# A change to a kernel

A Trainium2 kernel in raw Bass. Each change is traced through the code before it is run; then its result is given, and at the end why.

## The inputs

From the reference program:

~~~python
D_MODEL = 1024
BATCH = 1
SEQ = 2048
DEPTH = 1
CTX_LEN = 256
GRID_W = 64
D_MIX = D_MODEL
CHUNK = 128
EPS = 1e-6
RET_HEADS = 4
RET_WIDTH = D_MIX // 2
RET_DK = RET_WIDTH // RET_HEADS
RET_DV = RET_WIDTH // RET_HEADS
ROPE_BASE = 10000.0
SSD_WIDTH = D_MIX - RET_WIDTH
SSD_HEADDIM = 64
SSD_HEADS = SSD_WIDTH // SSD_HEADDIM
SSD_GROUPS = 2
SSD_HPG = SSD_HEADS // SSD_GROUPS
SSD_STATE = 128
SSD_CONV = 5
SSD_CONV_CH = SSD_WIDTH + 2 * SSD_GROUPS * SSD_STATE
D_PROJ = 4 * RET_WIDTH + SSD_WIDTH + SSD_CONV_CH + 2 * SSD_HEADS
MOE_GROUPS = 4
EXPERTS_PER_GROUP = 8
N_EXPERTS = MOE_GROUPS * EXPERTS_PER_GROUP
TOP_K = 2
D_EXPERT = D_MODEL // 2
MOE_BLOCK = 128
kernel_name = "hybrid_retention_ssd_hmoe_prefix_dit"
~~~

The reference program's inputs, by name, type and shape:

~~~text
x: float32 [1, 2048, 1024]
c: float32 [1, 1024]
ctx: float32 [1, 256, 1024]
c_ctx: float32 [1024]
w_mod: float32 [1, 1024, 6144]
b_mod: float32 [1, 6144]
norm_pre_mix: float32 [1, 1024]
norm_post_mix: float32 [1, 1024]
norm_pre_ffn: float32 [1, 1024]
norm_post_ffn: float32 [1, 1024]
w_in: float32 [1, 1024, 3600]
w_out: float32 [1, 1024, 1024]
ret_decay_f: float32 [1, 4]
ret_decay_b: float32 [1, 4]
ret_gn_w: float32 [1, 512]
ssd_conv_w: float32 [1, 5, 1024]
ssd_conv_b: float32 [1, 1024]
ssd_dt_bias_f: float32 [1, 8]
ssd_dt_bias_b: float32 [1, 8]
ssd_a_log_f: float32 [1, 8]
ssd_a_log_b: float32 [1, 8]
ssd_d: float32 [1, 8]
ssd_norm_w: float32 [1, 512]
moe_w_rg: float32 [1, 1024, 4]
moe_b_rg: float32 [1, 4]
moe_w_re: float32 [1, 4, 1024, 8]
moe_b_re: float32 [1, 4, 8]
moe_w_gate: float32 [1, 32, 1024, 512]
moe_w_up: float32 [1, 32, 1024, 512]
moe_w_down: float32 [1, 32, 512, 1024]
~~~

## The kernel

This version passes the check below. Parts that the changes do not touch are left out, as marked.

~~~python
import math
from contextlib import ExitStack
import numpy as np
import concourse.bass as bass
from concourse import mybir
F32 = mybir.dt.float32
I32 = mybir.dt.int32
F32R = mybir.dt.float32r
U32 = mybir.dt.uint32
ALU = mybir.AluOpType
ACT = mybir.ActivationFunctionType
AX = mybir.AxisListType.X
P = 128
D = 1024
KD = D // P
SEQ = 2048
CTX = 256
NT = (SEQ + CTX) // P
NCT = CTX // P
NL = SEQ // P
RH = 4
RW = 512
SH = 8
# ... lines 24 to 41 left out
    def __init__(self, sem, per=1, credit=0):
        self.sem, self.per, self.credit = sem, per, credit
    def at(self, turn, n=None):
        return turn * self.per + (self.credit + (self.per if n is None else n))
class Landing:
    def __init__(self, sems, dmas=1, credit=0):
        self.sems, self.dmas, self.credit = sems, dmas, credit
    def sem(self, slot):
        return self.sems[slot]
    def at(self, use):
        return use * (16 * self.dmas) + (16 * self.dmas + self.credit)
class Kit:
# ... lines 54 to 60 left out
    def counter(self, name, per=1, credit=0):
        return Counter(self.semaphore(name), per, credit)
    def landing(self, name, slots=1, dmas=1, credit=0):
        return Landing([self.semaphore(f"{name}{s}") for s in range(slots)], dmas, credit)
# ... lines 65 to 68 left out
    def sb(self, name, shape, dt=F32, stack=None, side="left"):
        return (stack or self.keep).enter_context(self.nc.sbuf_tensor(name, shape, dt, side=side))
    def at(self, name, shape, offset, dt=F32):
        return self.nc.alloc_sbuf_tensor_at(name, shape, dt, offset=offset)
    def places(self, offset):
        taken = [-(-offset // 32) * 32]
        def place(name, shape, dt=F32):
            here = taken[0]
            taken[0] += -(-4 * math.prod(shape[1:]) // 32) * 32
            return self.at(name, shape, here, dt)
# ... lines 79 to 96 left out
        "dd": kit.sb("dd", [P, NT, 4, SH], stack=st, side="right"),
# ... lines 98 to 104 left out
        "tri": kit.sb("tri", [P, 5, P], side="right"),
# ... lines 106 to 118 left out
def tile_of(dram, t, lo=None, hi=None):
# ... lines 120 to 126 left out
def front(nc, kit, io, g, dram):
    NGR = NT // 2
    LAST_TURN = NGR - 1
    NB = 6
    EXT = 2 * P + 6
    OUT = 2 * P + 2
    NS = NT * SH
# ... lines 134 to 164 left out
    with ExitStack() as st:
# ... lines 166 to 182 left out
        place = kit.places(nc.sbuf_top)
# ... lines 184 to 190 left out
        place = kit.places(g["w_high_at"])
        chb = place("ch", [P, NCH, EXT])
        zt = place("z_out", [P, 2, 512])
        rel = place("rel", [P, 4, P])
        cw = place("cw", [P, CONV, NCH])
        cb = place("cb", [P, NCH])
        bias = place("dt_bias", [P, 2, SH])
        alog = place("a_log", [P, 2, SH])
        lg = place("lg", [P, 2, RH])
        dec = place("ret_decay", [P, 2, RH])
        relk = place("relk", [P, 2])
        dtc = kit.at("dt_rows", [32, NT * P], g["w_low_at"])
        place = kit.places(g["w_low_at"])
# ... lines 204 to 214 stand in the diff
        c_in = kit.landing("c_in", dmas=2)
        ident_in = kit.landing("ident_in")
        cols_in = kit.landing("mod_columns_in", dmas=2)
# ... lines 218 to 222 left out
        spread = kit.counter("c_spread", 2)
# ... lines 224 to 231 left out
        qk_out = kit.landing("qk_out", 2)
        vg_out = kit.landing("vg_out", 2)
# ... lines 234 to 241 left out
        rows_in = kit.landing("mod_rows_in", dmas=2)
# ... lines 243 to 264 left out
        msum = kit.counter("mod_sum_ready")
        fin = kit.counter("mod_row_ready", 2)
# ... lines 267 to 273 stand in the diff
            e = edve if by_dve(p, o) else eact[p]
            eng.wait_ge(e.sem, LEFT[p][t, o])
# ... lines 276 to 287 left out
        def _(sp):
            xsrc = io["x"].rearrange("o (t p) d -> (o t) p d", p=P)
            wsrc = io["w_in"].rearrange("o (k p) f -> p (o k) f", p=P)
            def load_x(t):
                for j in range(2):
                    if t:
                        sp.wait_ge(xTd.sem, xTd.at(t - 1, j + 1))
                    src = xsrc[(t - 1) * 2 + j] if t else io["ctx"][0, j * P:(j + 1) * P, :]
                    sp.dma_start(xt[:, j], src).then_inc(x_in.sem(j), 16)
# ... lines 297 to 325 left out
            def store_qk(t):
                lo = 512 if is_ctx(0, t) else 0
                for j in range(2):
                    left(sp, 0, t, 2 + j)
                    sp.dma_start(dram["tok"][t * 2 + j, :, lo:1024], tok[:, j, lo:1024]).then_inc(qk_out.sem(j), 16)
            def store_vg(t):
                hi = 3 * 512 if is_ctx(0, t) else 4 * 512
                for j in range(2):
                    left(sp, 0, t, (4 if is_ctx(0, t) else 6) + j)
                    sp.dma_start(dram["tok"][t * 2 + j, :, 1024:hi], tok[:, j, 1024:hi]).then_inc(vg_out.sem(j), 16)
# ... lines 336 to 390 left out
            for n, d in enumerate("fb"):
                sp.dma_start(bias[:, n], io[f"ssd_dt_bias_{d}"].to_broadcast([P, SH])).then_inc(one, 16)
                sp.dma_start(alog[:, n], io[f"ssd_a_log_{d}"].to_broadcast([P, SH])).then_inc(one, 16)
                sp.dma_start(dec[:, n], io[f"ret_decay_{d}"].to_broadcast([P, RH])).then_inc(one, 16)
# ... lines 395 to 397 left out
            sp.dma_start(g["tri"][:], io["tri"]).then_inc(one, 16)
            sp.dma_start(g["wn"][:, 0:4], io["ret_gn_w"].rearrange("o (k p) -> p (o k)", p=P), allow_slow_non_contiguous=True).then_inc(one, 16)
            sp.dma_start(g["wn"][:, 4:8], io["ssd_norm_w"].rearrange("o (k p) -> p (o k)", p=P), allow_slow_non_contiguous=True).then_inc(one, 16)
            for j in range(2):
                sp.wait_ge(qk_out.sem(j), qk_out.at(LAST_TURN))
                sp.wait_ge(vg_out.sem(j), vg_out.at(LAST_TURN))
# ... lines 404 to 420 left out
            def load_rows(n):
                if n:
                    sp.wait_ge(fin.sem, fin.at(n - 1))
                else:
# ... lines 425 to 430 stand in the diff
                if u and u < LAST_TURN:
# ... lines 432 to 437 left out
                if not is_ctx(1, u):
# ... lines 439 to 446 stand in the diff
                    n = u // 2 - 1
# ... lines 448 to 451 left out
                sp.wait_ge(z_out.sem(j), z_out.at(LAST_TURN - 1))
# ... lines 453 to 458 stand in the diff
            for count, at in EPS_OF.items():
# ... lines 460 to 466 left out
                    rstd_root(nc, g, pool, eps_added, t, j + 1, stat[:, j, 1:2], stat[:, j, 0:1], D).then_inc(rstd.sem, 1)
# ... lines 468 to 473 stand in the diff
                act.wait_ge(x_in.sem(j), x_in.at(t))
# ... lines 475 to 479 left out
            def modulate(t, j):
# ... lines 481 to 487 left out
                for k in range(KD):
                    m = nc.scalar.activation(hraw[:, k], xT[:, k], ACT.Identity,
                                             bias=g["cols"][:, 0, k, c:c + 1], scale=g["cols"][:, 1, k, c:c + 1])
# ... lines 491 to 498 left out
            def evacuate(t, o):
# ... lines 500 to 505 left out
                else:
                    if t:
                        act.wait_ge(vg_out.sem(j), vg_out.at(t - 1))
# ... lines 509 to 559 left out
            def take(t, b):
# ... lines 561 to 572 left out
                for c in (2 * b, 2 * b + 1):
                    nc.scalar.activation(v[:, c], chb[:, c, 0:OUT], ACT.Identity, bias=cb[:, c:c + 1], scale=cw[:, 0, c:c + 1]).then_inc(firsts.sem, 1)
            for t in range(NGR):
# ... lines 576 to 583 left out
                if t == 0:
# ... lines 585 to 587 left out
                    nc.scalar.activation(dt_r[:], dt_z[:], ACT.Exp, scale=-1.0).then_inc(dact.sem, 1)
                    act.wait_ge(small_in.sem(0), small_in.at(0))
# ... lines 590 to 596 stand in the diff
                    m.then_inc(tabs.sem, 1)
                    act.wait_ge(dstep.sem, 21)
                    nc.scalar.activation(g["DT"][:], g["DT"][:], ACT.Exp)
                    for h in range(RH):
                        nc.scalar.activation(g["Dq"][:, 0, h], rel[:, 2], ACT.Exp, scale=lg[:, 0, h:h + 1])
                        nc.scalar.activation(g["Dq"][:, 1, h], rel[:, 3], ACT.Exp, scale=lg[:, 1, h:h + 1])
                    for d in range(2):
                        nc.scalar.activation(g["Dk"][:, d], lg[:, d], ACT.Exp, scale=relk[:, d:d + 1])
                        nc.scalar.activation(g["Dtot"][:, d], lg[:, d], ACT.Exp, scale=float(P)).then_inc(tabs.sem, 1)
# ... lines 606 to 611 left out
        def _(pe):
# ... lines 613 to 632 left out
            def products(p, s, o):
                c, j = OUTS[p][o]
                bank = acc[:, o % NB]
# ... lines 636 to 656 left out
            pe.wait_ge(spread.sem, spread.at(0))
# ... lines 658 to 682 left out
            def dt_turn():
# ... lines 684 to 686 left out
                for t in range(NT):
                    m = nc.tensor.matmul(two[:, 0, t * 16:(t + 1) * 16], dtc[:, t * P:(t + 1) * P], halves[:], start=True, stop=True)
                m.then_inc(dtt.sem, 1)
            def dt_sums():
                pe.wait_ge(small_in.sem(0), small_in.at(0))
                pe.wait_ge(dstep.sem, 15)
                for d, tris in enumerate(((0, 1, 4), (2, 3, 4))):
# ... lines 694 to 705 stand in the diff
            for t in range(NGR):
                s = (NGR + t) % 2
                pe.wait_ge(h_in.sem(s), h_in.at(t // 2))
                for o in made(1, t):
                    free(1, t, o)
                    products(1, s, o).then_inc(ready[1].sem, 1)
                    if o == 1 and t == 0:
# ... lines 713 to 718 stand in the diff
        def _(dve):
            V = nc.vector
# ... lines 721 to 723 left out
            def low_h(t, j):
# ... lines 725 to 728 left out
                V.tensor_tensor(to, hraw[:], high_.bitcast(F32), ALU.subtract).then_inc(hTl.sem, 1)
            def low(n):
                whole, high_, low_ = piece(n)
                dve.wait_ge(whs.sem, n + 1)
                V.tensor_tensor(low_, whole, high_.bitcast(F32), ALU.subtract).then_inc(wls.sem, 1)
            products = [0]
            def turned(t, o):
# ... lines 736 to 743 left out
                if t:
                    dve.wait_ge(qk_out.sem(j), qk_out.at(t - 1))
# ... lines 746 to 757 left out
            def low_first(n):
                c, ks = FIRST[n]
                dve.wait_ge(fhs.sem, n + 1)
                V.tensor_tensor(wl[:, PLACE[c], ks], w_first[:, n % RING], wh[:, PLACE[c], ks].bitcast(F32), ALU.subtract).then_inc(fls.sem, 1)
# ... lines 762 to 765 left out
            for n in range(2):
                V.tensor_copy(both[:, :, n * 64:(n + 1) * 64], g["csil"][:, n, :, None].to_broadcast([P, KD, 64])).then_inc(spread.sem, 1)
# ... lines 768 to 780 left out
            for n in range(2):
                V.tensor_tensor(g["cols"][:, n], turned_cols[:, n], bcol[:, n, :, None].to_broadcast([P, KD, 2]), ALU.add).then_inc(cols.sem, 1)
# ... lines 783 to 815 left out
            def part_sum(m):
# ... lines 817 to 819 left out
                if k == 0:
# ... lines 821 to 824 left out
                    else:
                        left(dve, 0, LAST_TURN, 7)
                        for j in range(2):
                            dve.wait_ge(qk_out.sem(j), qk_out.at(LAST_TURN))
                            dve.wait_ge(vg_out.sem(j), vg_out.at(LAST_TURN))
# ... lines 830 to 833 left out
            def finish(n):
                dve.wait_ge(msum.sem, n + 1)
                dve.wait_ge(rows_in.sem(0), rows_in.at(n))
# ... lines 837 to 850 left out
            def steps_and_decays():
                dve.wait_ge(small_in.sem(0), small_in.at(0))
                dve.wait_ge(dtt.sem, dtt.at(0))
                step(V.tensor_tensor(dt_y[:], two[:, 0, 0:NT * 16].rearrange("p (t d h) -> p t d h", t=NT, d=2), bias[:].unsqueeze(1).to_broadcast([P, NT, 2, SH]), ALU.add))
# ... lines 855 to 867 left out
                V.scalar_tensor_tensor(out=dt_dt[:], in0=dt_r[:], scalar=2.0, in1=dt_y[:], op0=ALU.mult, op1=ALU.add).then_inc(tabs.sem, 1)
                dve.wait_ge(tabs.sem, 1)
                step(V.tensor_tensor(da[:].rearrange("p d t h -> p t d h"), dt_dt[:], alog[:].unsqueeze(1).to_broadcast([P, NT, 2, SH]), ALU.mult))
# ... lines 871 to 877 stand in the diff
                for h in range(RH):
                    last = V.scalar_tensor_tensor(out=g["DT"][:, h], in0=rel[:, 0], scalar=lg[:, 0, h:h + 1], in1=g["DT"][:, h], op0=ALU.mult, op1=ALU.add)
# ... lines 880 to 889 stand in the diff
                        if k == 1:
# ... lines 891 to 902 left out
            for t in range(NGR):
                if t == 0:
                    steps_and_decays()
                for b in range(4):
                    if t < LAST_TURN:
# ... lines 908 to 913 stand in the diff
def u_start(tile):
    return CONTEXT_AT if isinstance(tile, int) and tile < NCT else LATENT_AT
def heads(v, n):
    return v.unsqueeze(2).to_broadcast([P, v.shape[1], n])
def tile_row(t4, t, k):
    return t4[:, bass.ds(t, 1), k, :].rearrange("p o h -> p (o h)")
def states(nc, kit, io, g, dram):
    TURNS = NT + NCT
    with ExitStack() as st:
# ... lines 923 to 927 left out
        sb = kit.sb("s_sb", [P, 2, 2, 512], stack=st)
# ... lines 929 to 937 left out
        kds = kit.counter("s_k_decayed", 1, credit=4)
        xws = kit.counter("s_x_weighted", 1, credit=2)
        dec_r = kit.counter("s_ret_decayed")
        dec = kit.counter("s_ssd_decayed")
        ups = kit.counter("s_update_ready", 1, credit=4)
        news = kit.counter("s_state_ready", 2, credit=4)
        zero = kit.counter("s_zero")
# ... lines 945 to 954 left out
        def _(sp):
            def load(t, ring, use, s, tile, back, state, stored):
                n = ring[1]
                sp.wait_ge(ups.sem, ups.at(t - 4))
                sp.wait_ge(kds.sem, kds.at(t - 4))
                sp.dma_start(kv[:, n], tile_of(dram["tok"], tile, 512, 3 * 512)).then_inc(kv_in.sem(n), 16)
                sp.wait_ge(turned.sem, turned.at(t - 4))
                sp.dma_start(uc[:, n], dram["u"][0:6, :, bass.ds(tile * P + u_start(tile), P)].rearrange("c p t -> p c t")).then_inc(u_in.sem(n), 16)
            turns(sp, load)
        @block.gpsimd
        def _(pool):
            pool.sem_inc(kds.sem, kds.credit)
            nc.gpsimd.memset(sb[:, 0], 0.0)
            nc.gpsimd.memset(g["sf"][:, 0], 0.0).then_inc(zero.sem, 1)
            pool.wait_ge(zero.sem, zero.at(0))
            def body(t, ring, use, s, tile, back, state, stored):
                pool.wait_ge(kv_in.sem(ring[1]), kv_in.at(ring[0]))
                pool.wait_ge(ups.sem, ups.at(t - 2))
                nc.gpsimd.tensor_tensor(kd[:, s].rearrange("p (h e) -> p h e", h=RH), kv[:, ring[1], 0:512].rearrange("p (h e) -> p h e", h=RH),
                                                heads(g["Dk"][:, int(back)], P), ALU.mult).then_inc(kds.sem, 1)
                pool.wait_ge(news.sem, news.at(t - 1, 1))
                nc.gpsimd.tensor_tensor(sd[:, 1].rearrange("p (h e) -> p h e", h=SH), state[:, s, 1].rearrange("p (h e) -> p h e", h=SH),
                                                heads(tile_row(g["E"], tile, 5 if back else 2), SP_), ALU.mult).then_inc(dec.sem, 1)
            turns(pool, body)
        @block.tensor
        def _(pe):
            pe.sem_inc(turned.sem, turned.credit)
            pe.sem_inc(ups.sem, ups.credit)
            def body(t, ring, use, s, tile, back, state, stored):
# ... lines 984 to 992 left out
                pe.wait_ge(kds.sem, kds.at(t))
# ... lines 994 to 1011 left out
                    act.dma_start(tile_of(dram["sb"], tile), state[:, s].rearrange("p a b -> p (a b)")).then_inc(s_out.sem(s), 16)
# ... lines 1013 to 1016 left out
        def _(dve):
            dve.sem_inc(xws.sem, xws.credit)
            dve.sem_inc(news.sem, news.credit)
            def body(t, ring, use, s, tile, back, state, stored):
                dve.wait_ge(turned.sem, turned.at(t, 1))
                dve.wait_ge(ups.sem, ups.at(t - 2))
                nc.vector.tensor_tensor(xw[:, s].rearrange("p (h e) -> p h e", h=SH), xT[:, s].rearrange("p (h e) -> p h e", h=SH),
                                                heads(tile_row(g["E"], tile, 4 if back else 1), SP_), ALU.mult).then_inc(xws.sem, 1)
                dve.wait_ge(zero.sem, zero.at(0))
                dve.wait_ge(news.sem, news.at(t - 1))
                nc.vector.tensor_tensor(sd[:, 0].rearrange("p (h e) -> p h e", h=RH), state[:, s, 0].rearrange("p (h e) -> p h e", h=RH),
                                                heads(g["Dtot"][:, int(back)], P), ALU.mult).then_inc(dec_r.sem, 1)
                dve.wait_ge(dec_r.sem, dec_r.at(t))
                dve.wait_ge(dec.sem, dec.at(t))
                dve.wait_ge(ups.sem, ups.at(t))
                if stored:
                    dve.wait_ge(s_out.sem(1 - s), s_out.at(use - 1 if s else use - 2))
# ... lines 1034 to 1036 left out
def mixing(nc, kit, io, g, dram):
    with ExitStack() as st:
# ... lines 1039 to 1043 left out
        sb = kit.sb("m_sb", [P, 2, 2, 512], stack=st)
        qk = kit.sb("m_qk", [P, 2, 512], stack=st)
        qd = kit.sb("m_qd", [P, 2, 512], stack=st)
        xs = kit.sb("m_xs", [P, 512], stack=st)
# ... lines 1048 to 1054 stand in the diff
        sd = kit.sb("m_sd", [P, 2, 512], stack=st)
        t1 = kit.sb("m_t1", [P, 512], stack=st)
# ... lines 1057 to 1065 left out
        bank = kit.ps("m_bank", [P, 8, 512], st)
        qk_in = kit.landing("m_qk_in", 2)
        d_in = kit.landing("m_skip_in", dmas=2)
# ... lines 1069 to 1071 left out
        sb_in = kit.landing("m_sb_in", 2)
        y_out = kit.landing("m_y_out", 2, credit=16)
# ... lines 1074 to 1083 stand in the diff
        gate = kit.counter("m_decays_gated", 2, credit=2)
        yret = kit.counter("m_y_ret", 1, credit=1)
        yssd = kit.counter("m_y_ssd", 2, credit=2)
        upr = kit.counter("m_ret_update_ready", 1, credit=1)
        ups = kit.counter("m_ssd_update_ready", 1, credit=1)
        dec = kit.counter("m_state_decayed", 2, credit=2)
# ... lines 1090 to 1095 left out
        ysum = kit.counter("m_ssd_summed", 4, credit=4)
        ssq = kit.counter("m_ssd_ssq", 1, credit=1)
        ssd_gated = kit.counter("m_ssd_gated", 1, credit=1)
        ret_gated = kit.counter("m_ret_gated", 1, credit=1)
        yssdn = kit.counter("m_ssd_normed", 1, credit=1)
        w_out_in = kit.landing("w_out_in", dmas=KD)
        mod_in = kit.landing("m_mod_in")
# ... lines 1103 to 1111 stand in the diff
            with eng.Fori(0, NL // 2 - 1) as i:
                for s in range(2):
# ... lines 1114 to 1118 left out
        def by(v, n):
            return v.rearrange("p (h e) -> p h e", h=n)
        @block.sync
        def _(sp):
            for s in range(2):
                sp.sem_inc(y_out.sem(s), y_out.credit)
            def load(t, use, s, tile):
# ... lines 1126 to 1131 stand in the diff
                sp.wait_ge(ssd_gated.sem, ssd_gated.at(t - 2))
                sp.wait_ge(ret_gated.sem, ret_gated.at(t - 2))
# ... lines 1134 to 1139 stand in the diff
            def issue_tok(s, tile):
                sp.dma_start(tok[:, s], tile_of(dram["tok"], tile, 2 * 512, 5 * 512)).then_inc(tok_in.sem(s), 16)
            for half in range(2):
                sp.dma_start(dcol[half * 64:half * 64 + 64, :], io["ssd_d"].rearrange("o (c h) -> o h c", h=2)[:, half].to_broadcast([64, 4]), allow_slow_non_contiguous=True).then_inc(d_in.sem(0), 16)
# ... lines 1144 to 1163 stand in the diff
                sp.wait_ge(y_out.sem(s), y_out.at(0))
                sp.dma_start(g["r_y"][:, s], tile_of(dram["y"], s + NCT)).then_inc(first_in.sem(0), 16)
# ... lines 1166 to 1186 stand in the diff
                if there(t):
                    pool.wait_ge(yrs.sem, yrs.at(t, 2))
                    pool.wait_ge(y_out.sem(s), y_out.at(use - 1))
                    pool.wait_ge(tok_in.sem(s), tok_in.at(use))
                    nc.gpsimd.tensor_tensor(yc[:, s, 0:512], yr[:], tok[:, s, 512:1024], ALU.mult).then_inc(ret_gated.sem, 1)
                    pool.wait_ge(ysum.sem, ysum.at(t, 4))
                    pool.wait_ge(yssdn.sem, yssdn.at(t - 1))
                    nc.gpsimd.tensor_tensor(t1[:], t3[:], tok[:, s, 1024:1536], ALU.mult).then_inc(ssd_gated.sem, 1)
                    pool.wait_ge(ssq.sem, ssq.at(t))
                    rstd_root(nc, g, pool, eps_added, t, 2, rs[:, 5:6], rs[:, 4:5], 512).then_inc(rstd.sem, 1)
                if there(t + 1):
                    pool.wait_ge(news.sem, news.at(t))
                    nc.gpsimd.tensor_tensor(by(sd[:, 0], RH), by(g["sf"][:, 1 - s, 0], RH), heads(g["Dtot"][:, 0], P), ALU.mult).then_inc(dec.sem, 1)
                    nc.gpsimd.tensor_tensor(by(sd[:, 1], SH), by(g["sf"][:, 1 - s, 1], SH), heads(tile_row(g["E"], t + (1 + NCT), 2), SP_), ALU.mult).then_inc(dec.sem, 1)
            turns(pool, body)
        @block.tensor
        def _(pe):
# ... lines 1204 to 1215 left out
            def body(t, use, s):
                n, nuse = 1 - s, use + s
                if there(t):
                    pe.wait_ge(sTs.sem, sTs.at(t))
                    pe.wait_ge(qdec.sem, qdec.at(t))
                    pe.wait_ge(sb_in.sem(s), sb_in.at(use))
                    pe.wait_ge(tok_in.sem(s), tok_in.at(use))
# ... lines 1223 to 1230 left out
                    pe.wait_ge(kds.sem, kds.at(t))
# ... lines 1232 to 1239 left out
                if there(t):
                    pe.wait_ge(exps.sem, exps.at(t))
# ... lines 1242 to 1244 left out
                    m.then_inc(yssd.sem, 1)
# ... lines 1246 to 1251 left out
                    pe.wait_ge(ysum.sem, ysum.at(t - 1))
                    pe.wait_ge(skips.sem, skips.at(0))
                    for c in range(4):
                        nc.tensor.matmul(bank[:, 1, c * P:(c + 1) * P], uc[:, s, c], skip[:, c], start=True, stop=False)
                        for h in (2 * c, 2 * c + 1):
                            m = nc.tensor.matmul(bank[:, 1, h * SP_:(h + 1) * SP_], L[:, h], xs[:, h * SP_:(h + 1) * SP_], start=False, stop=(h % 2 == 1))
                    m.then_inc(yssd.sem, 1)
                if there(t + 1):
# ... lines 1260 to 1263 left out
                    for h in range(RH):
                        m = nc.tensor.matmul(bank[:, 4, h * P:(h + 1) * P], qk[:, 1, h * P:(h + 1) * P], qk[:, 0, h * P:(h + 1) * P], start=True, stop=True)
                    m.then_inc(prod.sem, 1)
                    pe.wait_ge(news.sem, news.at(t))
# ... lines 1268 to 1279 stand in the diff
            for x in (left, exps, ssq, yrs, yssdn):
                act.sem_inc(x.sem, x.credit)
            def steps(t):
                act.wait_ge(gate.sem, gate.at(t - 1))
                for h in range(SH):
                    m = nc.scalar.activation(G[:, h], g["tri"][:, 0], ACT.Identity,
# ... lines 1286 to 1293 stand in the diff
                    nc.scalar.activation(qk[:, 1], bank[:, 3], ACT.Copy).then_inc(left.sem, 1)
                    act.wait_ge(qdec.sem, qdec.at(t + 1))
                    nc.scalar.activation(qk[:, 0], bank[:, 2], ACT.Copy).then_inc(left.sem, 1)
                if there(t):
                    act.wait_ge(nms.sem, nms.at(t))
                    act.wait_ge(ret_gated.sem, ret_gated.at(t - 1))
                    for h in range(RH):
                        m = nc.scalar.activation(yr[:, h * P:(h + 1) * P], bank[:, 0, h * P:(h + 1) * P], ACT.Identity, bias=nm[:, h:h + 1], scale=rs[:, h:h + 1])
                        if h % 2:
                            m.then_inc(yrs.sem, 1)
                if there(t + 1):
                    act.wait_ge(turned.sem, turned.at(t + 1, 3))
                    act.wait_ge(yssd.sem, yssd.at(t))
                    nc.scalar.activation(xs[:], bank[:, 2], ACT.Copy).then_inc(left.sem, 1)
                    act.wait_ge(turned.sem, turned.at(t + 1, 4))
                    act.wait_ge(ups.sem, ups.at(t))
                    nc.scalar.activation(bt[:], bank[:, 3, 0:SG * P], ACT.Copy).then_inc(left.sem, 1)
                if there(t):
# ... lines 1312 to 1319 stand in the diff
                    nc.scalar.activation(yc[:, s, 512:D], t1[:], ACT.Copy, scale=rs[:, 5:6]).then_inc(yssdn.sem, 1)
                    act.wait_ge(ret_gated.sem, ret_gated.at(t))
                    act.wait_ge(yssdn.sem, yssdn.at(t))
                    act.dma_start(tile_of(dram["y"], t + NCT), yc[:, s]).then_inc(y_out.sem(s), 16)
                    if s:
                        act.wait_ge(w_out_in.sem(0), w_out_in.at(0))
                        act.wait_ge(wn_whole.sem, wn_whole.at(0))
                        row = g["w_out"][:, bass.ds(use, 1), :].rearrange("p o f -> p (o f)")
                        nc.scalar.activation(row, row, ACT.Copy, scale=g["wn"][:, bass.ds(use, 1)]).then_inc(w_scaled.sem, 1)
# ... lines 1329 to 1332 left out
        def _(dve):
            for x in (qdec, xws, sTs, gate, news, ysum):
# ... lines 1335 to 1340 left out
            def body(t, use, s):
                if there(t):
                    tile = t + NCT
                    dve.wait_ge(spreads.sem, spreads.at(t))
                    dve.wait_ge(prod.sem, prod.at(t, 2))
                    nc.vector.tensor_tensor(G[:].rearrange("p (c r) n -> p c r n", c=SG), G[:].rearrange("p (c r) n -> p c r n", c=SG),
                                            bank[:, 7, 0:SG * P].rearrange("p (c n) -> p c n", c=SG).unsqueeze(2).to_broadcast([P, SG, SH // SG, P]), ALU.mult).then_inc(gate.sem, 1)
                    dve.wait_ge(exps.sem, exps.at(t))
                    dve.wait_ge(gate.sem, gate.at(t, 1))
                    nc.vector.tensor_tensor(L[:], L[:], G[:], ALU.mult).then_inc(gate.sem, 1)
# ... lines 1351 to 1356 left out
                    dve.wait_ge(dec.sem, dec.at(t))
                    nc.vector.tensor_tensor(g["sf"][:, 1 - s, 0], sd[:, 0], bank[:, 4], ALU.add).then_inc(news.sem, 1)
# ... lines 1359 to 1361 left out
                if there(t + 1):
                    dve.wait_ge(turned.sem, turned.at(t + 1, 1))
                    dve.wait_ge(yret.sem, yret.at(t))
                    for d in range(2):
                        nc.vector.tensor_tensor(qd[:, d], bank[:, 2], g["Dq"][:, d].rearrange("p h n -> p (h n)"), ALU.mult).then_inc(qdec.sem, 1)
                if there(t):
# ... lines 1368 to 1370 left out
                    dve.wait_ge(yssd.sem, yssd.at(t, 1))
                    dve.wait_ge(ssd_gated.sem, ssd_gated.at(t - 1))
                    nc.vector.tensor_tensor(by(t3[:], SH), by(bank[:, 5], SH), heads(tile_row(g["E"], tile, 0), SP_), ALU.mult).then_inc(ysum.sem, 1)
                    nc.vector.tensor_tensor(by(t2[:], SH), by(bank[:, 6], SH), heads(tile_row(g["E"], tile, 3), SP_), ALU.mult).then_inc(ysum.sem, 1)
                    dve.wait_ge(ups.sem, ups.at(t))
                    nc.vector.tensor_tensor(g["sf"][:, 1 - s, 1], sd[:, 1], bank[:, 7], ALU.add).then_inc(news.sem, 1)
                    dve.wait_ge(ysum.sem, ysum.at(t, 2))
                    nc.vector.tensor_tensor(t3[:], t3[:], t2[:], ALU.add).then_inc(ysum.sem, 1)
                    dve.wait_ge(yssd.sem, yssd.at(t, 2))
                    dve.wait_ge(ysum.sem, ysum.at(t, 3))
                    nc.vector.tensor_tensor(t3[:], t3[:], bank[:, 1], ALU.add).then_inc(ysum.sem, 1)
# ... lines 1382 to 1389 left out
def residual(nc, kit, io, g, dram):
    with ExitStack() as st:
# ... lines 1392 to 1405 left out
        py = kit.ps("r_py", [P, 2, 2, 512], st)
# ... lines 1407 to 1443 left out
        zeroed = kit.counter("o_zeroed", 5)
# ... lines 1445 to 1449 left out
        NA, NB = 15, 8
# ... lines 1451 to 1464 left out
        prod = kit.counter("r_product")
# ... lines 1466 to 1603 left out
                    nc.tensor.matmul(pr[:, 0:NE], g["tri"][:, 3], both[:, r % 2], start=True, stop=False)
                    nc.tensor.matmul(pr[:, 0:NE], g["tri"][:, 4], summed[:], start=False, stop=True).then_inc(ranked.sem, 1)
                    if r == NL - 1:
                        nc.tensor.matmul(pr[:, NE:2 * NE], g["tri"][:, 4], both[:, r % 2], start=True, stop=False)
                        nc.tensor.matmul(pr[:, NE:2 * NE], g["tri"][:, 4], summed[:], start=False, stop=True).then_inc(counted.sem, 1)
# ... lines 1609 to 1647 left out
        def _(dve):
# ... lines 1649 to 1683 left out
            def place(r):
                s = r % 2
                if r == 0:
                    dve.wait_ge(ruled.sem, ruled.at(0))
                dve.wait_ge(asked.sem, asked.at(r))
                link(V.scalar_tensor_tensor(out=dn[:], in0=ex[:, s], scalar=1.0, in1=den[:, s], op0=ALU.add, op1=ALU.mult))
                w0, w1 = (token[:, r, k, 2:3].bitcast(F32) for k in range(2))
                link(V.reciprocal(w0, dn[:]))
                link(V.tensor_tensor(w1, w0, ex[:, s], ALU.mult))
                dve.wait_ge(ranked.sem, ranked.at(r))
                if r == NL - 1:
                    dve.wait_ge(counted.sem, counted.at(0))
                link(V.tensor_tensor(summed[:], summed[:], both[:, s], ALU.add))
                link(V.tensor_tensor(rank[:], pr[:, 0:NE], first[:], ALU.add))
                link(V.tensor_tensor(wr2[:], oh[:, s], rank[:].unsqueeze(1).to_broadcast([P, 2, NE]), ALU.mult))
                link(V.tensor_reduce(sl[:], wr2[:], AX, ALU.add))
                link(V.tensor_copy(g["slots"][:, :, r], sl[:]))
                if r == NL - 1:
                    link(V.tensor_scalar(nb[:], pr[0:1, NE:2 * NE], 1.0, float(P - 1), ALU.max, ALU.add))
                    link(V.tensor_single_scalar(g["blocks"][:], nb[:], 7, ALU.arith_shift_right))
# ... lines 1704 to 1738 left out
def load_sixth(eng, io, raw, e, third, n, landed):
    src = ("moe_w_gate", "moe_w_up")[n]
    if third < 2:
        to = raw[:, third].rearrange("p (k n f) -> p k n f", k=KD, n=2)[:, :, n]
        eng.dma_start(to, io[src][0, bass.ds(e, 1), :, third * 256:(third + 1) * 256].rearrange("o (k p) f -> p (o k) f", p=P)).then_inc(landed, 16)
    else:
        to = raw[:, third, n * THIRD // 2:(n + 1) * THIRD // 2].rearrange("p (k f) -> p k f", k=2)
# ... lines 1746 to 1859 left out
                pool.indirect_dma_start(dram["ys"], bass.IndirectOffsetOnAxis(ap=held[:, 0, 1:2], axis=0), y[:], None, compute_op=ALU.add).then_inc(y_out.sem(0), 16)
# ... lines 1861 to 2030 left out
def combine(nc, kit, io, g, dram):
    GROUP = 2
    with ExitStack() as st:
# ... lines 2034 to 2045 left out
        def _(sp):
            for t in range(NL):
                sp.dma_start(yy[:, t], dram["ys"][t * P:(t + 1) * P, :]).then_inc(y_in.sem(t), 16)
# ... lines 2049 to 2078 left out
def program(nc, io):
    kit = Kit(nc)
    g = globals_of(kit)
    def scratch(name, shape):
        return nc.dram_tensor(name, shape, F32).ap()
    dram = {
        "tok": scratch("by_token", (NT, P, NTOK)),
        "dt": scratch("steps_by_channel", (32, NT * P)),
        "hh": scratch("modulated_high", (NT // 2, P, KD * 2 * P)),
# ... lines 2088 to 2093 stand in the diff
        "h2": scratch("second_norm", (SEQ, D)),
        "ids": nc.dram_tensor("tokens_sorted", (NE * STRIDE, IDS), I32).ap(),
        "ys": scratch("rows_summed", (SEQ + P, D)),
    }
    first_only, rows, tables, mixing_only = (ExitStack() for _ in range(4))
# ... lines 2099 to 2101 left out
    for stage in (front, states, mixing, residual, experts, combine):
# ... lines 2103 to 2105 left out
        if stage is states:
            first_only.close()
            g.update(after_front_of(kit, rows, mixing_only))
# ... lines 2109 to 2148 left out
def kernel(**inputs):
# ... lines 2150 to 2155 left out
    for name, a in {**given, **constants()}.items():
        arrays[f"in_{name}_dram"] = a
        io[name] = nc.dram_tensor(f"in_{name}_dram", a.shape, _mybir.dt.from_np(a.dtype), kind="ExternalInput").ap()
    for i, (shape, dtype) in enumerate(_OUTS):
        dt = _mybir.dt.from_np(np.dtype(dtype))
        io[f"out{i}"] = nc.dram_tensor(f"out_{i}_dram", shape, dt, kind="ExternalOutput").ap()
# ... lines 2162 to 2165 left out
~~~

## The check

Each version is built for the chip and then run in the instruction-level simulator with its race detector on. The run must end, and the outputs must be finite and agree with the reference within bounds. A version can fail by a data race, a semaphore race, a deadlock, NaN or inf, wrong values, a read of memory that it has not written, or a refusal by the build. The simulator fills memory that was never written with NaN and refuses most reads of bytes that still belong to an earlier tile.

## Change 1, to the kernel above

~~~diff
--- before.py
+++ after.py
@@ -204,11 +204,13 @@
         v = place("conv_out", [P, NCH, OUT])
         dt_raw, dt_y, dt_z, dt_r, dt_dt = (place(f"dt_{n}", [P, NT, 2, SH]) for n in ("raw", "y", "z", "r", "dt"))
         da = place("dt_da", [P, 2, NT, SH])
+        decay_row = place("decay_row", [P, 2, P])
         place = kit.places(under)
         macc = place("mod_part_sums", [P, 2, D])
         mrow = place("mod_row", [1, D])
         brow = place("b_mod_row", [1, D])
         nrow = place("norm_row", [1, D])
+        zero = place("zero_rows", [P, D // 2])
         xT = kit.ps("xT", [P, KD, P], st)
         two = xT[:].rearrange("p k t -> p (k t)").rearrange("p (b f) -> p b f", b=2)
         acc = kit.ps("proj_acc", [P, NB, 512], st)
@@ -267,7 +269,11 @@
         dtt = kit.counter("dt_turned")
         dstep = kit.counter("dt_step", 21)
         dact = kit.counter("dt_act", 4)
-        sums = kit.counter("dt_sums_ready")
+        sums = kit.counter("dt_sums_ready", 2)
+        row_sums = kit.counter("decay_rows_ready", 4)
+        rows_out = kit.landing("decay_rows_out", dmas=2)
+        zeroed = kit.counter("zero_rows_set")
+        ys_out = kit.landing("rows_summed_init", dmas=NL + 1)
         tabs = kit.counter("decay_tables", 5)
         block = st.enter_context(nc.Block())
         def left(eng, p, t, o):
@@ -425,6 +431,12 @@
                     sp.wait_ge(dtt.sem, dtt.at(0))
                 sp.dma_start(brow[:], io["b_mod"][:, (2 + n) * D:(3 + n) * D]).then_inc(rows_in.sem(0), 16)
                 sp.dma_start(nrow[:], io[("norm_post_mix", "norm_pre_ffn", "norm_pre_ffn", "norm_post_ffn")[n]]).then_inc(rows_in.sem(0), 16)
+            def clear(n):
+                if n == 0:
+                    sp.wait_ge(zeroed.sem, zeroed.at(0))
+                if n <= NL:
+                    rows = dram["ys"][n * P:(n + 1) * P, :].rearrange("p (h d) -> p h d", h=2)
+                    sp.dma_start(rows, zero[:].unsqueeze(1).to_broadcast([P, 2, D // 2])).then_inc(ys_out.sem(0), 16)
             load_slab(0)
             load_slab(1)
             for u in range(NGR):
@@ -439,8 +451,14 @@
                     store_z(u)
                 load_slab(4 * u + 3)
                 store_u(u, 0)
+                if u == 2:
+                    sp.wait_ge(row_sums.sem, row_sums.at(0))
+                    for d in range(2):
+                        sp.dma_start(dram["decays"][d].rearrange("(q n) -> q n", n=P), decay_row[:, d]).then_inc(rows_out.sem(0), 16)
+                clear(2 * u)
                 load_slab(4 * u + 4)
                 store_u(u, 1)
+                clear(2 * u + 1)
                 load_slab(4 * u + 5)
                 store_u(u, 2)
                 if u and u % 2 == 0:
@@ -453,6 +471,8 @@
             for b in range(4):
                 sp.wait_ge(u_out.sem(b), u_out.at(LAST_TURN))
             sp.wait_ge(mod_out.sem(0), mod_out.at(QUARTERS - 1))
+            sp.wait_ge(rows_out.sem(0), rows_out.at(0))
+            sp.wait_ge(ys_out.sem(0), ys_out.at(0))
         @block.gpsimd
         def _(pool):
             nc.gpsimd.memset(g["neghalf"][:], -0.5).then_inc(consts.sem, 1)
@@ -468,6 +488,10 @@
             is_ready(pool, 0, LAST_TURN, 7)
             nc.gpsimd.memset(chb[:, :, 0:4], 0.0).then_inc(padded.sem, 1)
             nc.gpsimd.memset(chb[:, :, EXT - 2:EXT], 0.0).then_inc(padded.sem, 1)
+            for j in range(2):
+                pool.wait_ge(qk_out.sem(j), qk_out.at(LAST_TURN))
+                pool.wait_ge(vg_out.sem(j), vg_out.at(LAST_TURN))
+            nc.gpsimd.memset(zero[:], 0.0).then_inc(zeroed.sem, 1)
         @block.scalar
         def _(act):
             def square(t, j):
@@ -590,7 +614,7 @@
                     nc.scalar.activation(alog[:], alog[:], ACT.Exp).then_inc(dact.sem, 1)
                     nc.scalar.activation(dec[:], dec[:], ACT.Exp).then_inc(dact.sem, 1)
                 if t == 1:
-                    act.wait_ge(sums.sem, sums.at(0))
+                    act.wait_ge(sums.sem, 1)
                     for d in range(2):
                         m = nc.scalar.activation(g["E"][:, :, 3 * d:3 * d + 3, :].rearrange("p t k h -> p k t h"),
                                                  two[:, d, 0:3 * NS].rearrange("p (k t h) -> p k t h", k=3, t=NT), ACT.Exp)
@@ -694,12 +718,17 @@
                     for n, tri in enumerate(tris):
                         m = nc.tensor.matmul(two[:, d, n * NS:(n + 1) * NS], g["tri"][:, tri], da[:, d].rearrange("p t h -> p (t h)"), start=True, stop=True)
                 m.then_inc(sums.sem, 1)
+            def decay_rows():
+                pe.wait_ge(row_sums.sem, 2)
+                for d in range(2):
+                    m = nc.tensor.matmul(two[:, d, 0:P], da[:, d, NCT:].rearrange("p t h -> p (t h)"), g["tri"][:, 2 * d], start=True, stop=True)
+                m.then_inc(sums.sem, 1)
             def mod_sum(n):
                 pe.wait_ge(part.sem, (n + 1) * KD)
                 if n:
                     pe.wait_ge(fin.sem, fin.at(n - 1, 1))
                 else:
-                    pe.wait_ge(tabs.sem, 2)
+                    pe.wait_ge(row_sums.sem, row_sums.at(0))
                 for half in range(2):
                     m = nc.tensor.matmul(two[0:1, half], g["tri"][:, 4, 0:1], macc[:, n % 2, half * 512:(half + 1) * 512], start=True, stop=True)
                 m.then_inc(msum.sem, 1)
@@ -713,6 +742,8 @@
                         dt_turn()
                     if o == 1 and t == 1:
                         dt_sums()
+                    if o == 4 and t == 1:
+                        decay_rows()
                     if o == 3 and t and t % 2 == 0:
                         mod_sum(t // 2 - 1)
         @block.vector
@@ -871,7 +902,6 @@
                 dd = g["dd"]
                 V.tensor_tensor(dd[:, :, 0], dt_dt[:, :, 0], dt_dt[:, :, 1], ALU.subtract)
                 V.tensor_copy(dd[:, :, 1], dt_dt[:, :, 1])
-                V.tensor_copy(dd[:, :, 2:4], da[:].rearrange("p d t h -> p t d h"))
                 step(V.tensor_scalar(lg[:], dec[:], -1.0, None, ALU.mult))
                 for h in range(RH):
                     step(V.tensor_scalar(g["DT"][:, h], rel[:, 1], lg[:, 1, h:h + 1], None, ALU.mult))
@@ -880,10 +910,18 @@
                 step(last)
             def weights():
                 dve.wait_ge(tabs.sem, 2)
+                V.tensor_copy(g["dd"][:, :, 3], two[:, 1, 0:NS].rearrange("p (t h) -> p t h", t=NT)).then_inc(row_sums.sem, 1)
+                dve.wait_ge(row_sums.sem, 1)
+                V.tensor_tensor(g["dd"][:, :, 2], two[:, 0, 0:NS].rearrange("p (t h) -> p t h", t=NT), g["dd"][:, :, 3], ALU.subtract).then_inc(row_sums.sem, 1)
                 for d in range(2):
                     w = g["E"][:, :, 3 * d + 1, :]
                     m = V.tensor_tensor(w, w, dt_dt[:, :, d], ALU.mult)
                 m.then_inc(tabs.sem, 1)
+            def rows_of_decays():
+                dve.wait_ge(sums.sem, 2)
+                V.tensor_copy(decay_row[:, 1], two[:, 1, 0:P]).then_inc(row_sums.sem, 1)
+                dve.wait_ge(row_sums.sem, 3)
+                V.tensor_tensor(decay_row[:, 0], decay_row[:, 1], two[:, 0, 0:P], ALU.subtract).then_inc(row_sums.sem, 1)
             def taps(t, b):
                 for k in range(1, CONV):
                     for i, c in enumerate((2 * b, 2 * b + 1)):
@@ -908,6 +946,8 @@
                         part_sum(4 * t + b)
                     if t == 1 and b == 0:
                         weights()
+                    if t == 1 and b == 3:
+                        rows_of_decays()
                     if b == 2 and t and t % 2 == 0:
                         finish(t // 2 - 1)
                     taps(t, b)
@@ -1048,7 +1088,7 @@
         bt = kit.sb("m_bt", [P, SG * P], stack=st)
         kd = kit.sb("m_kd", [P, 512], stack=st)
         xw = kit.sb("m_xw", [P, 512], stack=st)
-        dav = kit.sb("m_dav", [P, 2, SH * P], stack=st)
+        rows = kit.sb("m_decay_rows", [P, 2, 2, SH, P], stack=st)
         sT = kit.sb("m_sT", [P, 512], stack=st)
         L = kit.sb("m_L", [P, SH, P], stack=st)
         G = kit.sb("m_G", [P, SH, P], stack=st)
@@ -1074,10 +1114,13 @@
         turned = kit.counter("m_transposed", 4, credit=4)
         left = kit.counter("m_transposed_copied", 4, credit=4)
         qdec = kit.counter("m_q_decayed", 2, credit=2)
-        davs = kit.counter("m_da_spread", 2, credit=2)
+        rows_in = kit.landing("m_decay_rows_in", 2)
+        above = kit.counter("m_backward_above_forward", 1)
+        bwd = kit.counter("m_decays_backward", 1)
+        less = kit.counter("m_decays_lesser", 1)
         kds = kit.counter("m_k_decayed", 1, credit=1)
         xws = kit.counter("m_x_weighted", 1, credit=1)
-        prod = kit.counter("m_products", 3, credit=3)
+        prod = kit.counter("m_products", 2, credit=2)
         exps = kit.counter("m_decays_exp", 1, credit=1)
         sTs = kit.counter("m_scores_decayed", 1, credit=1)
         spreads = kit.counter("m_steps_spread", 1)
@@ -1103,9 +1146,6 @@
         first_in = kit.landing("r_first_rows_in", dmas=4)
         wn_whole = kit.counter("m_w_out_gain_ready")
         w_scaled = kit.counter("m_w_out_scaled", KD)
-        zero = kit.sb("m_zero", [P, D // 2], stack=st)
-        zeroed = kit.counter("m_zeroed")
-        ys_init = kit.landing("rows_summed_init", dmas=NL + 1)
         block = st.enter_context(nc.Block())
         def turns(eng, body):
             body(-1, -1, 1)
@@ -1126,6 +1166,8 @@
                 sp.wait_ge(turned.sem, turned.at(t - 2, 2))
                 sp.wait_ge(kds.sem, kds.at(t - 2))
                 issue_qk(s, tile)
+                sp.wait_ge(exps.sem, exps.at(t - 2))
+                issue_rows(s, tile)
                 sp.wait_ge(yssd.sem, yssd.at(t - 2))
                 issue_u(s, tile)
                 sp.wait_ge(upr.sem, upr.at(t - 2))
@@ -1134,6 +1176,9 @@
                 issue_tok(s, tile)
             def issue_qk(s, tile):
                 sp.dma_start(qkt[:, s], tile_of(dram["tok"], tile, 0, 2 * 512)).then_inc(qk_in.sem(s), 16)
+            def issue_rows(s, tile):
+                src = dram["decays"][:, (tile - NCT) * SH * P:(tile - NCT + 1) * SH * P]
+                sp.dma_start(rows[:, s].rearrange("p d h n -> p d (h n)"), src.unsqueeze(0).to_broadcast([P, 2, SH * P])).then_inc(rows_in.sem(s), 16)
             def issue_u(s, tile):
                 sp.dma_start(uc[:, s], dram["u"][:, :, bass.ds(tile * P + LATENT_AT, P)].rearrange("c p t -> p c t")).then_inc(u_in.sem(s), 16)
                 sp.dma_start(sb[:, s].rearrange("p a b -> p (a b)"), tile_of(dram["sb"], tile)).then_inc(sb_in.sem(s), 16)
@@ -1144,20 +1189,13 @@
             sp.dma_start(g["mod"][:].rearrange("p a b -> p (a b)"), dram["mod"].to_broadcast([P, 4 * D])).then_inc(mod_in.sem(0), 16)
             for s in range(2):
                 issue_qk(s, NCT + s)
+                issue_rows(s, NCT + s)
                 issue_u(s, NCT + s)
                 issue_tok(s, NCT + s)
             for k in range(KD):
                 sp.dma_start(g["w_out"][:, k], io["w_out"][0, k * P:(k + 1) * P, :]).then_inc(w_out_in.sem(0), 16)
-            sp.wait_ge(zeroed.sem, zeroed.at(0))
-            def clear(n):
-                rows = dram["ys"][n * P:(n + 1) * P, :].rearrange("p (h d) -> p h d", h=2)
-                sp.dma_start(rows, zero[:].unsqueeze(1).to_broadcast([P, 2, D // 2])).then_inc(ys_init.sem(0), 16)
             for t in range(2, NL):
                 load(t, t // 2, t % 2, t + NCT)
-                clear(t)
-            for n in (0, 1, NL):
-                clear(n)
-            sp.wait_ge(ys_init.sem(0), ys_init.at(0))
             sp.wait_ge(mod_in.sem(0), mod_in.at(0))
             for s in range(2):
                 sp.dma_start(g["r_x"][:, s], tile_of(io["x"].rearrange("o (t p) d -> (o t) p d", p=P), s)).then_inc(first_in.sem(0), 16)
@@ -1166,21 +1204,23 @@
             sp.wait_ge(first_in.sem(0), first_in.at(0))
         @block.gpsimd
         def _(pool):
-            nc.gpsimd.memset(zero[:], 0.0).then_inc(zeroed.sem, 1)
-            for x in (davs, kds, dec, ssd_gated, ret_gated):
+            for x in (kds, dec, ssd_gated, ret_gated):
                 pool.sem_inc(x.sem, x.credit)
-            def spread(t, d):
-                pool.wait_ge(prod.sem, prod.at(t - 1))
-                nc.gpsimd.tensor_tensor(by(dav[:, d], SH), g["tri"][:, 2 * d].unsqueeze(1).to_broadcast([P, SH, P]),
-                                        heads(tile_row(g["dd"], t + NCT, 2 + d), P), ALU.mult).then_inc(davs.sem, 1)
+            def backward_less(t, use, s):
+                pool.wait_ge(rows_in.sem(s), rows_in.at(use))
+                nc.gpsimd.tensor_tensor(rows[:, s, 1], rows[:, s, 1], heads(tile_row(g["dd"], t + NCT, 3), P), ALU.subtract).then_inc(bwd.sem, 1)
+            def lesser(t, s):
+                pool.wait_ge(bwd.sem, bwd.at(t))
+                pool.wait_ge(above.sem, above.at(t))
+                nc.gpsimd.tensor_tensor(rows[:, s, 1], rows[:, s, 1], rows[:, s, 0], ALU.subtract).then_inc(less.sem, 1)
             def body(t, use, s):
                 if there(t + 1):
-                    spread(t + 1, 0)
+                    backward_less(t + 1, use + s, 1 - s)
                 if there(t):
                     pool.wait_ge(stats.sem, stats.at(t))
                     rstd_root(nc, g, pool, eps_added, t, 1, rs[:, 0:4], mv[:, :, 1], 1).then_inc(rstd.sem, 1)
                 if there(t + 1):
-                    spread(t + 1, 1)
+                    lesser(t + 1, 1 - s)
                     pool.wait_ge(qk_in.sem(1 - s), qk_in.at(use + s))
                     pool.wait_ge(upr.sem, upr.at(t))
                     nc.gpsimd.tensor_tensor(by(kd[:], RH), by(qkt[:, 1 - s, 512:1024], RH), heads(g["Dk"][:, 0], P), ALU.mult).then_inc(kds.sem, 1)
@@ -1268,12 +1308,6 @@
                     for c in range(SG):
                         m = nc.tensor.matmul(bank[:, 7, c * P:(c + 1) * P], uc[:, n, 4 + c], uc[:, n, 6 + c], start=True, stop=True)
                     m.then_inc(prod.sem, 1)
-                    pe.wait_ge(davs.sem, davs.at(t + 1))
-                    pe.wait_ge(ysum.sem, ysum.at(t, 2))
-                    for half in range(2):
-                        for d in range(2):
-                            m = nc.tensor.matmul(bank[:, 5 + half], g["tri"][:, 1 + 2 * d], dav[:, d, half * 512:(half + 1) * 512], start=(d == 0), stop=(d == 1))
-                    m.then_inc(prod.sem, 1)
             turns(pe, body)
         @block.scalar
         def _(act):
@@ -1286,8 +1320,15 @@
                                              scale=g["dd"][:, bass.ds(t + NCT, 1), 0, h:h + 1].rearrange("p a b -> p (a b)"),
                                              bias=g["dd"][:, bass.ds(t + NCT, 1), 1, h:h + 1].rearrange("p a b -> p (a b)"))
                 m.then_inc(spreads.sem, 1)
+            def excess(t, use, s):
+                act.wait_ge(rows_in.sem(s), rows_in.at(use))
+                for h in range(SH):
+                    m = nc.scalar.activation(rows[:, s, 0, h], rows[:, s, 0, h], ACT.Relu,
+                                             bias=g["dd"][:, bass.ds(t + NCT, 1), 2, h:h + 1].rearrange("p a b -> p (a b)"))
+                m.then_inc(above.sem, 1)
             def body(t, use, s):
                 if there(t + 1):
+                    excess(t + 1, use + s, 1 - s)
                     steps(t + 1)
                     act.wait_ge(turned.sem, turned.at(t + 1, 2))
                     act.wait_ge(prod.sem, prod.at(t, 1))
@@ -1312,8 +1353,9 @@
                     act.wait_ge(ssd_gated.sem, ssd_gated.at(t))
                     nc.scalar.activation(sq[:], t1[:], ACT.Square, accum_out=rs[:, 4:5]).then_inc(ssq.sem, 1)
                 if there(t + 1):
-                    act.wait_ge(prod.sem, prod.at(t + 1))
-                    nc.scalar.activation(L[:].rearrange("p h n -> p (h n)"), bank[:, 5:7].rearrange("p a b -> p (a b)"), ACT.Exp).then_inc(exps.sem, 1)
+                    act.wait_ge(yssd.sem, yssd.at(t))
+                    act.wait_ge(less.sem, less.at(t + 1))
+                    nc.scalar.activation(L[:], rows[:, 1 - s, 1], ACT.Exp).then_inc(exps.sem, 1)
                 if there(t):
                     act.wait_ge(rstd.sem, rstd.at(t, 2))
                     act.wait_ge(y_out.sem(s), y_out.at(use - 1))
@@ -2088,6 +2130,7 @@
         "hl": scratch("modulated_low", (NT // 2, P, KD * 2 * P)),
         "u": scratch("convolved", (NCH, P, NT * P + LATENT_AT)),
         "mod": scratch("modulation_rest", (1, 4 * D)),
+        "decays": scratch("decay_sums", (2, NL * SH * P)),
         "sb": scratch("backward_states", (NT, P, D)),
         "y": scratch("mixed", (NT, P, D)),
         "x1": scratch("after_mixing", (NL, P, D)),
~~~

### Trace

1. Hunks in order.
- Front places `decay_row` [P,2,P] after `da`, and `zero` [P,512] after `nrow`.
- `sums` becomes two increments per turn. `row_sums`, `rows_out`, `zeroed` and `ys_out` are new.
- sync: `clear(n)`, the `decays` stores at u == 2, and two closing waits.
- gpsimd: waits on `qk_out`/`vg_out`, then a memset of `zero`.
- scalar waits `sums` 1. tensor gains `decay_rows` at o == 4, t == 1, and `mod_sum(0)` waits `row_sums` 4.
- vector: `dd[:, :, 2:4]` no longer copies `da`; `weights` fills it; `rows_of_decays` is new.
- Mixing: `dav` becomes `rows` [P,2,2,8,128]; `davs` and the third product go; `above`, `bwd`, `less` and `rows_in` arrive; banks 5 and 6 lose one use; the zeroing leaves.
- DRAM `decays` (2, 16384).

2. Does the new formula equal the old one? The old matmuls gave sum over k of tri[1+2d][k,m]·tri[2d][k,n]·da[k]. Taking tri 0/1 as the inclusive and strict masks, as their use in the `E` tables fits, the forward part is F(n)−F(m) for n ≥ m and the backward part is B(n)−B(m) for n < m. Now row 1 holds B(n), row 0 holds B(n)−F(n), `dd` 3 is B(m) and `dd` 2 is F(m)−B(m). Relu gives max(0, bwd−fwd), and bwd minus that is min(bwd, fwd). With negative log decays, fwd is the smaller for n ≥ m and bwd for n < m; on the diagonal both are 0. The values agree up to fp32 cancellation.

3. Shapes. `decay_rows` has lhsT `da[:, d, NCT:]` of 16·8 = 128 columns and rhs tri[2d], so out[(t h), n] fits `two[:, d, 0:P]`. The store view `(q n)` puts q = t·8+h. Mixing reads elements (tile−2)·1024 to the next 1024, order h n. These match. `tile` is a Python integer in both callers, so the slice is static.

4. `row_sums`, by hand: the copy to `dd` 3 makes 1, the subtract 2, `decay_row` 1 makes 3, `decay_row` 0 makes 4; all come from vector. Waits: vector 1 and 3, tensor 2 and 4, sync 4. `sums`: `dt_sums` makes 1, `decay_rows` 2, both from tensor. No other engine contributes to either.

5. PSUM `two`. `weights` waits `tabs` 2, which scalar's last `E` exp supplies, so scalar's reads are over before vector's. `decay_rows` overwrites only after `row_sums` 2, when both vector reads have finished. `mod_sum(0)`, at t == 2, waits 4. Reads and overwrites of both banks are therefore chained. Each vector subtract takes one PSUM input and one SBUF input.

6. Could tensor hang at o == 4 of t == 1? It needs `weights`, which vector runs at t == 1, b == 0, before `taps(1, 0)`. That needs scalar's exp, which waits `sums` 1 from `dt_sums` at o == 1. Vector's t == 0 taps need t == 0 products, already issued. The remaining link is what scalar does at t == 1 before its exp: the loop's first eight lines are left out, and so are five after the block. If those eight took every block of t == 1, tensor's later outputs would be wanted first and a cycle would exist. No printed line shows that, so the point stays a risk.

7. Sync at u == 2 waits for `row_sums` 4. The needed work belongs to t == 1; `store_u(2, ...)` comes around it, and slabs up to 4·2+3 have been issued. Vector at t == 1, b == 3 does not depend on a later sync step in the printed lines. The two stores reach 32, which `rows_out.at(0)` expects.

8. `clear`: u from 0 to 8 gives n 0..17, with n ≤ 16 issued, 17 DMAs, equal to NL+1. The memset waits for PE's product 7 of pass 0's last turn and all `tok` stores. Does `zero` lie over something still live? It begins 20 KiB above `under` (8+4+4+4), beyond the 16 KiB of `tok`. What lies there is left out. The row loads additionally wait `dtt`, which the memset does not, so this too stays open. The closing wait covers every source read.

9. Mixing slots. body(−1,−1,1) uses `rows_in.at(0)` of slot 0; t = 0 uses slot 1, use 0; t = 1 prepares t = 2 with use 0+1, slot 0, wait 32. Refill of slot t%2 waits `exps.at(t - 2)`. Exp follows `less`, which follows scalar's relu and both gpsimd subtractions, so every user of that slot is finished. `bwd`, `above` and `less` carry no credit, and at(0) = 1 is reached in the prologue.

10. The removed tensor wait `ysum.at(t, 2)`: what keeps the next writes of banks 5 and 6 behind vector's reads? Tensor waits `exps.at(t)` before the lines leading to the first `yssd`. The exp for t is issued in body t−1 after the Square, whose `ssd_gated.at(t-1)` follows gpsimd's `ysum.at(t-1, 4)`. Scalar is strict FIFO by the Trainium skill's page "TensorE: Matmul & The Clock Gate". The reads are ordered first by this longer path.

11. `L`: exp(t+1) overwrites it after `yssd.at(t)`, that is after tensor's last use. At t = −1 the value is the credit 2. `prod` at 2 per turn serves `at(t,1)` and `at(t,2)`; the bank 7 product still waits `news.at(t)`. gpsimd touches only SBUF in its new subtractions, consistent with its lack of a PSUM port.

12. Order in mixing: scalar's `excess` waits only on DMA; gpsimd's `backward_less` likewise, `lesser` on scalar; exp on `lesser`. Gpsimd's `stats(t)` comes from the present turn, whose exp was done in the previous body. No circle appears.

13. Space: mixing grows 8 KiB for `rows` and gives back 2 KiB of `m_zero`; front adds 1 and 2 KiB. The totals cannot be formed.

14. Forecast: no printed line gives a fault. The riskiest new access is the write of banks 5 and 6 without the old wait, closed by `act.wait_ge(ssd_gated.sem, ssd_gated.at(t))` before the exp. Doubt remains over the bytes under `zero`, the t == 1 order on scalar, and space. A pass is expected.

Verdict before the run: it passes the check (chance of passing: 69 in 100).

### Result

The version passed the check. It also gave the right result on a Trainium2 chip.

## Why change 1 passed

A near version failed with a semaphore race:

~~~text
SemaphoreRace: PE (I-4236) waits for semaphore $180 decay_tables >= 3, which can be met by Activation (I-1231) (incremented it to 2), Activation (I-1243) (incremented it to 3) and also by Activation (I-1231) (incremented it to 2), Activation (I-1243) (incremented it to 3), Activation (I-1245) (incremented it to 5): on hardware the wait may pass after either.
~~~

From that version to this one:

~~~diff
--- before.py
+++ after.py
@@ -271,5 +271,5 @@
         dact = kit.counter("dt_act", 4)
         sums = kit.counter("dt_sums_ready", 2)
-        row_sums = kit.counter("decay_rows_ready", 3)
+        row_sums = kit.counter("decay_rows_ready", 4)
         rows_out = kit.landing("decay_rows_out", dmas=2)
         zeroed = kit.counter("zero_rows_set")
@@ -720,5 +720,5 @@
                 m.then_inc(sums.sem, 1)
             def decay_rows():
-                pe.wait_ge(tabs.sem, 3)
+                pe.wait_ge(row_sums.sem, 2)
                 for d in range(2):
                     m = nc.tensor.matmul(two[:, d, 0:P], da[:, d, NCT:].rearrange("p t h -> p (t h)"), g["tri"][:, 2 * d], start=True, stop=True)
@@ -913,5 +913,5 @@
                 V.tensor_copy(g["dd"][:, :, 3], two[:, 1, 0:NS].rearrange("p (t h) -> p t h", t=NT)).then_inc(row_sums.sem, 1)
                 dve.wait_ge(row_sums.sem, 1)
-                V.tensor_tensor(g["dd"][:, :, 2], two[:, 0, 0:NS].rearrange("p (t h) -> p t h", t=NT), g["dd"][:, :, 3], ALU.subtract)
+                V.tensor_tensor(g["dd"][:, :, 2], two[:, 0, 0:NS].rearrange("p (t h) -> p t h", t=NT), g["dd"][:, :, 3], ALU.subtract).then_inc(row_sums.sem, 1)
                 for d in range(2):
                     w = g["E"][:, :, 3 * d + 1, :]
@@ -921,5 +921,5 @@
                 dve.wait_ge(sums.sem, 2)
                 V.tensor_copy(decay_row[:, 1], two[:, 1, 0:P]).then_inc(row_sums.sem, 1)
-                dve.wait_ge(row_sums.sem, 2)
+                dve.wait_ge(row_sums.sem, 3)
                 V.tensor_tensor(decay_row[:, 0], decay_row[:, 1], two[:, 0, 0:P], ALU.subtract).then_inc(row_sums.sem, 1)
             def taps(t, b):
~~~

The tightest place is the reuse of `two`. `weights` reads both halves of it for `dd` 3 and `dd` 2, and `decay_rows` on tensor then overwrites `two[:, d, 0:P]`. The line that keeps this right is `pe.wait_ge(row_sums.sem, 2)`: every `row_sums` increment comes from vector, and the second sits on the subtract that reads `two[:, 0, 0:NS]`, so the value 2 has one meaning.

The near version had `pe.wait_ge(tabs.sem, 3)` there and no increment on that subtract. `tabs` has two writers: vector's `dt_dt` makes 1, scalar's last `E` exp makes 2, and then vector's `m.then_inc(tabs.sem, 1)` in `weights` and scalar's two `Dtot` activations add three more with no order printed between the engines. The message shows Activation reaching 2 (I-1231), 3 (I-1243) and 5 (I-1245); the last two are likely the `Dtot` activations, with vector's increment as the 4 between. So tensor's wait for 3 could pass on scalar's progress, without vector's reads being done.

The deciding rule behind the message: an increment that a wait did not count, and that could stand in for one that it counted, must be ordered after the wait or after the increments that it counted. The new increment moves the later values up by one, hence 3 in `rows_of_decays` and 4 per turn.

The trace in hindsight. The forecast was right. Steps 4 and 5 decide it: `row_sums` 1 to 4 all come from vector, and `decay_rows` follows "only after `row_sums` 2", the very wait that the near version lacked. Step 14 named banks 5 and 6 as the riskiest access instead; its closing chain in step 10 holds.

Step 6, "so are five after the block": the mark "lines 606 to 611 left out" spans six, but the last of them must be the decorator of the printed `def _(pe):`, so five remain for scalar and the step's count stands.

The other numbers recount: 17 clears, 32 for the stores, 20 KiB below `zero`, 8 KiB growth for `rows`, `rows_in` 32.

Steps 6, 8 and 13 rested on left-out lines, and step 2 guessed the masks. The pass settles scalar's order at t == 1, the bytes under `zero`, space and the values; the chip run also gave the right result.

To carry over. When a PSUM region is given a new writer, check that the wait before that write covers the last read, by an increment attached to it or by a longer path such as that of step 10. Check too that any increment of the same semaphore which that wait does not count, and which could stand in for one that it counts, is ordered after the wait or after the increments it counts, as was not so with scalar's and vector's increments of `tabs`.
